# A change to a kernel

A Trainium2 kernel in raw Bass. Each change is traced through the code before it is run; then its result is given, and at the end why.

## The inputs

From the reference program:

~~~python
D_MODEL = 1024
BATCH = 1
SEQ = 256
DEPTH = 2
DEC_BATCH = 8
DEC_SEQ = 16
PAST_LEN = 512
CHUNK = 64
N_A_LAYERS = DEPTH // 2
N_B_LAYERS = DEPTH - N_A_LAYERS
D_FF = 2816
SSM_GROUP = 16
N_GROUPS = D_MODEL // SSM_GROUP
SSM_STATE = 64
DT_MIN = 1e-3
DT_MAX = 1e-1
N_HEADS = 16
HEAD_DIM = D_MODEL // N_HEADS
N_LEFT_CHUNKS = 8
BAND_PAST = N_LEFT_CHUNKS * CHUNK
BAND = (N_LEFT_CHUNKS + 1) * CHUNK
MAX_REL = 128
N_REL = 2 * MAX_REL + 1
EPS = 1e-6
SCALE = HEAD_DIM ** -0.5
NEG_INF = -1e30
kernel_name = 'yoco_s5_chunkband_relbias_encoder_step'
_drawn_inputs = setup_inputs
def setup_inputs(seed: int = 0) -> dict:
    key = jax.random.key(seed)
    ks = jax.random.split(key, 24)
    f32 = jnp.float32
    D = D_MODEL
    def nrm(k, shape, scale):
        return scale * jax.random.normal(k, shape, f32)
    cache_rows = min(BAND_PAST, PAST_LEN)
    ssm_state_shape = (N_A_LAYERS, DEC_BATCH, N_GROUPS, SSM_STATE)
    return {
        'x_prompt': nrm(ks[0], (BATCH, SEQ, D), 1.0),
        'x_sample': nrm(ks[1], (DEC_BATCH, DEC_SEQ, D), 1.0),
        'state_ssm_re': nrm(ks[2], ssm_state_shape, 0.1),
        'state_ssm_im': nrm(ks[3], ssm_state_shape, 0.1),
        'cache_k': nrm(ks[4], (DEC_BATCH, cache_rows, N_HEADS, HEAD_DIM), 1.0),
        'cache_v': nrm(ks[5], (DEC_BATCH, cache_rows, N_HEADS, HEAD_DIM), 1.0),
        'norm_gains': 1.0 + nrm(ks[6], (DEPTH, 6, D), 0.05),
        'ffn1_w_in': nrm(ks[7], (DEPTH, D, 2 * D_FF), D ** -0.5),
        'ffn1_w_out': nrm(ks[8], (DEPTH, D_FF, D), D_FF ** -0.5),
        'ffn2_w_in': nrm(ks[9], (DEPTH, D, 2 * D_FF), D ** -0.5),
        'ffn2_w_out': nrm(ks[10], (DEPTH, D_FF, D), D_FF ** -0.5),
        'ssm_lambda_re': -0.5 * jnp.exp(nrm(ks[11], (N_A_LAYERS, N_GROUPS, SSM_STATE), 0.01)),
        'ssm_lambda_im': math.pi * jnp.broadcast_to(jnp.arange(SSM_STATE, dtype=f32), (N_A_LAYERS, N_GROUPS, SSM_STATE)),
        'ssm_log_step': jax.random.uniform(ks[12], (N_A_LAYERS, N_GROUPS), f32, math.log(DT_MIN), math.log(DT_MAX)),
        'ssm_b_re': nrm(ks[13], (N_A_LAYERS, N_GROUPS, SSM_STATE, SSM_GROUP), (2 * SSM_GROUP) ** -0.5),
        'ssm_b_im': nrm(ks[14], (N_A_LAYERS, N_GROUPS, SSM_STATE, SSM_GROUP), (2 * SSM_GROUP) ** -0.5),
        'ssm_c_re': nrm(ks[15], (N_A_LAYERS, N_GROUPS, SSM_GROUP, SSM_STATE), SSM_STATE ** -0.5),
        'ssm_c_im': nrm(ks[16], (N_A_LAYERS, N_GROUPS, SSM_GROUP, SSM_STATE), SSM_STATE ** -0.5),
        'ssm_d': nrm(ks[17], (N_A_LAYERS, D), 1.0),
        'ssm_w_glu': nrm(ks[18], (N_A_LAYERS, D, 2 * D), D ** -0.5),
        'kv_norm': 1.0 + nrm(ks[19], (D,), 0.05),
        'w_kv': nrm(ks[20], (D, 2 * D), D ** -0.5),
        'attn_w_q': nrm(ks[21], (N_B_LAYERS, D, D), D ** -0.5),
        'attn_w_o': nrm(ks[22], (N_B_LAYERS, D, D), D ** -0.5),
        'attn_rel_bias': nrm(ks[23], (N_B_LAYERS, N_HEADS, N_REL), 0.2),
    }
def setup_inputs(seed=0):
    import zlib
    import numpy as np
    out = dict(_drawn_inputs(seed))
    spreads = {}
    factors = {}
    for name, (base, spread) in spreads.items():
        noise = np.random.default_rng([zlib.crc32(name.encode()), seed]).standard_normal(out[name].shape)
        drawn = base * np.exp(spread * noise) if base else spread * noise
        out[name] = __import__('jax').numpy.asarray(drawn.astype(out[name].dtype))
    for name, factor in factors.items():
        out[name] = (out[name] * factor).astype(out[name].dtype)
    return out
~~~

## The kernel

This version passes the check below. Parts that the changes do not touch are left out, as marked.

~~~python
import math
import numpy as np
import concourse.bass as bass
from concourse import mybir
F32 = mybir.dt.float32
F32R = mybir.dt.float32r
ALU = mybir.AluOpType
ACT = mybir.ActivationFunctionType
AX_X = mybir.AxisListType.X
P = 128
D = 1024
DT = D // P
SEQ = 256
NB = 8
LS = 16
TOK = SEQ + NB * LS
# ... lines 17 to 21 left out
NS = 64
# ... lines 23 to 29 left out
NH = 16
HD = 64
KC = 512
KB = KC // P
KN = KC + LS
NREL = 257
PAD = 128
EPS = 1e-6
SCALE = HD ** -0.5
NEG = -1e30
# ... lines 40 to 42 left out
STAGES = [("in", 22), ("out", 8), ("glu", 8), ("in", 22), ("out", 8), ("kv", 8),
          ("in", 22), ("out", 8), ("q", 4), ("o", 4), ("in", 22), ("out", 8)]
STARTS = [sum(c for _, c in STAGES[:i]) for i in range(len(STAGES) + 1)]
# ... lines 46 to 51 left out
def inputs_of(nc, shapes):
    return {n: nc.dram_tensor(f"in_{n}_dram", s, F32, kind="ExternalInput").ap() for n, s in shapes.items()}
class Link:
    def __init__(self, eng, sem):
        self.eng, self.sem, self.n = eng, sem, 0
    def mark(self, ins):
        self.n += 1
        ins.then_inc(self.sem, 1)
        return self.n
    def settle(self, n=None):
        self.eng.wait_ge(self.sem, self.n if n is None else n)
# ... lines 63 to 65 left out
def build(nc, A, O, scratch):
    base = 16512
    place = {"at": base}
    def sb(name, shape, dt=F32, at=None):
        size = 4 * int(np.prod(shape[1:]))
        if at is None:
            at = place["at"]
            place["at"] += (size + 31) // 32 * 32
        return nc.alloc_sbuf_tensor_at(name, shape, dt, offset=at)
# ... lines 75 to 79 left out
    ident = sb("ident", [P, P])
# ... lines 81 to 83 left out
    consts = sb("consts", [P, 3])
# ... lines 85 to 91 left out
    ffn_temps = place["at"]
# ... lines 93 to 97 left out
    R = place["at"]
# ... lines 99 to 103 left out
    def region(plan, skip=0):
        at = R + 4 * skip
        out = []
        for name, shape, dt in plan:
            out.append(sb(name, shape, dt, at=at))
            at += (4 * int(np.prod(shape[1:])) + 31) // 32 * 32
        assert at <= 229344, (at, name)
        return out
    gain_rows, prow, lstep, table_rev = region([
        ("gain_rows", [112, P], F32), ("prow", [NPAIR, NTAB + 12, P], F32), ("lstep", [NPAIR, 4], F32),
        ("table_rev", [NH, PAD + NREL], F32)], skip=2 * DT * TOK)
    (ssm_t, ssm_m, ssm_ca, ssm_f, ssm_tmp, ssm_e0, ssm_u, b_nat, c_nat, c_z, c_masked, ca_tmp, st_rows, st_in,
     ) = region([
# ... lines 117 to 122 left out
         ("ssm_u", [P, DT, TOK], F32),
# ... lines 124 to 129 left out
         ("st_in", [P, 2, NB, NPAIR], F32)])
    st_out = sb("st_out", [P, 2, NB, NPAIR], at=ffn_temps)
    st_prompt = sb("st_prompt", [P, 2, NPAIR], at=ffn_temps + 4 * 2 * NB * NPAIR)
    ssm_g = y
    gv = y[:].rearrange("p a b -> p (a b)").rearrange("p (r j s q) -> p r j s q", r=2, j=HP, s=NC16)
# ... lines 135 to 152 stand in the diff
    def acc(s, h):
        return psum[:, s + 2 * h, 0:TOK]
    names = """const_landed io_landed const_made gain_rows_t tables_t gains_ready
        w_hi_ready w_lo_ready chunk_done acc_read
        x_transposed x_new x_hi_ready x_lo_ready squared sq_added total_ready std_ready rstd_ready
# ... lines 158 to 169 stand in the diff
        kind = STAGES[stage][0]
        if kind == "in":
            w = {0: A["ffn1_w_in"][0], 3: A["ffn2_w_in"][0], 6: A["ffn1_w_in"][1], 10: A["ffn2_w_in"][1]}[stage]
        elif kind == "out":
            w = {1: A["ffn1_w_out"][0], 4: A["ffn2_w_out"][0], 7: A["ffn1_w_out"][1], 11: A["ffn2_w_out"][1]}[stage]
        else:
            w = {"glu": A["ssm_w_glu"], "q": A["attn_w_q"], "o": A["attn_w_o"]}[kind][0] if kind != "kv" else A["w_kv"]
        if kind in ("in", "glu"):
            v = w.rearrange("(k p) (h n) -> h p k n", p=P, h=2)
            return [v[h][:, :, bass.ts(i, P)] for h in range(2)]
        v = w.rearrange("(k p) n -> p k n", p=P)
        if kind == "out":
            return [v[:, h * (FT // 2):(h + 1) * (FT // 2), bass.ts(i, P)] for h in range(2)]
        return [v[:, h * (DT // 2):(h + 1) * (DT // 2), bass.ts(i, 2 * P)] for h in range(2)]
# ... lines 184 to 205 left out
    with nc.Block() as block:
        @block.sync
        def _(sp):
            def load(dst, src, sem):
                sp.dma_start(dst, src).then_inc(sem, 16)
# ... lines 211 to 223 left out
            def weights(stage, first=0, last=None):
                kind, count = STAGES[stage]
                last = count if last is None else last
                def one(i, s, n, wait):
                    if wait:
                        sp.wait_ge(S["w_lo_ready"], n - 1)
                    for dst, src in zip(weight_slot(w_raw[s], kind), weight_source(stage, i)):
                        sp.dma_start(dst, src).then_inc(w_landed[s], 16)
                n0 = STARTS[stage]
                if n0 + first < 2:
                    for i in range(2):
                        one(i, i, n0 + i, False)
                    first = 2
                if first < last:
                    with sp.Fori(first // 2, last // 2) as turn:
                        i = turn * 2
                        for s in range(2):
                            one(i + s, s, i + (n0 + s), True)
            weights(0, 0, 2)
            sp.wait_ge(S["trp_made"], 1)
            sp.dma_start(scratch["bias"], table_rev[:]).then_inc(S["trp_stored"], 16)
            sp.wait_ge(S["trp_stored"], 16)
            skew = bass.AP(tensor=scratch["bias"].tensor, offset=PAD, ap=[[PAD + NREL, NH], [-1, P], [1, SEQ]])
            sp.dma_start(scratch["tiles"], skew).then_inc(S["trp_stored"], 16)
# ... lines 248 to 250 left out
            sp.wait_ge(S["chunk_done"], STARTS[2])
# ... lines 252 to 254 left out
            load(c_nat[:, 1], A["ssm_c_im"][0].rearrange("(t g) c s -> (g c) t s", g=8), S["ssm_landed"])
            for ri, n in enumerate(("state_ssm_re", "state_ssm_im")):
                load(st_rows[:, ri], A[n][0].rearrange("(t b) (j g) s -> (b j) t (g s)", t=2, g=2), S["ssm_landed"])
            sp.wait_ge(S["sout_ready"], 1)
            for ri, n in enumerate(("ssm_re_s", "ssm_im_s")):
                sp.dma_start(O[n][0].rearrange("(t b) (j g) s -> (b j) t (g s)", t=2, g=2), st_rows[:, ri]).then_inc(S["stored"], 16)
            for ri, n in enumerate(("ssm_re_p", "ssm_im_p")):
                sp.dma_start(O[n][0, 0].rearrange("(j g) s -> j (g s)", g=2), c_masked[0:NPAIR, ri]).then_inc(S["stored"], 16)
            weights(2, 4)
            weights(3)
            weights(4)
            weights(5)
            weights(6, 0, 4)
            sp.wait_ge(S["kv_copied_v"], DT * TT // 4)
            sp.wait_ge(S["kv_copied_a"], DT * TT // 4)
            kvo = [kv_tok[:, :, w * D:(w + 1) * D] for w in range(2)]
            for w, (np_, ns_) in enumerate((("k_p", "k_s"), ("v_p", "v_s"))):
                sp.dma_start(O[np_][0].rearrange("(t p) h d -> p t (h d)", p=P), kvo[w][:, 0:2]).then_inc(S["stored"], 16)
                sp.dma_start(O[ns_].rearrange("b l h d -> (b l) (h d)"), kvo[w][:, 2]).then_inc(S["stored"], 16)
            sp.dma_start(scratch["v"].rearrange("(t p) d -> p t d", p=P), kvo[1]).then_inc(S["stored"], 16)
            sp.dma_start(scratch["kT"].rearrange("p (m t) -> p m t", m=DT), kvT[:, 0:DT, :]).then_inc(S["stored"], 16)
# ... lines 276 to 317 stand in the diff
            ov = x_out[:]
            sp.wait_ge(S["out_copied_v"], TT)
            sp.wait_ge(S["out_copied_a"], TT)
            sp.dma_start(O["y_prompt"][0].rearrange("(t p) d -> p t d", p=P), ov[:, 0:2]).then_inc(S["stored"], 16)
            sp.dma_start(O["y_sample"].rearrange("b l d -> (b l) d"), ov[:, 2]).then_inc(S["stored"], 16)
            sp.wait_ge(S["stored"], 16 * 12)
        @block.scalar
        def _(act):
            link = Link(act, S["act_link"])
            def split_hi(s, n, kind, wait_used):
                act.wait_ge(w_landed[s], ((n - s) * 16) + 32)
                if wait_used:
                    act.wait_ge(S["chunk_done"], n - 1)
                z = slot_size(kind)
                act.activation(w_hi[s][:, 0:z], w_raw[s][:, 0:z], ACT.Copy).then_inc(S["w_hi_ready"], 1)
            def prepare_next(stage, i, s):
                kind, count = STAGES[stage]
                split_hi(s, i + (STARTS[stage] + 2), kind, True)
# ... lines 336 to 352 left out
            def root(j):
# ... lines 354 to 356 left out
                act.activation(std[:], psum[:, TOT, 0:TOK], ACT.Sqrt, bias=consts[:, 0:1], scale=1.0 / D).then_inc(S["std_ready"], 1)
            def split_x(name, col, xn0, norm):
                for m in range(DT):
                    act.wait_ge(S["x_new"], xn0 + m + 1)
                    act.activation(x_hi[:, m, :], x[:, m, :], ACT.Copy, scale=gain(col + m)).then_inc(S["x_hi_ready"], 1)
# ... lines 362 to 368 left out
            def out_step(norm):
                def f(m, s, n):
                    act.wait_ge(S["acc_read"], n + 1)
                    square(y[:, bass.ds(m, 1), :] if not isinstance(m, int) else y[:, m:m + 1, :], m + norm * DT, s)
                return f
            def glu_step(norm):
                def f(m, s, n):
                    act.wait_ge(S["chunk_done"], n + 1)
# ... lines 377 to 379 left out
            def o_step(norm):
                def f(i, s, n):
                    act.wait_ge(S["acc_read"], n + 1)
# ... lines 383 to 397 left out
            act.activation(row[COS], row[ANG], ACT.Sin, bias=consts[0:NPAIR, 1:2], scale=-1.0).then_inc(S["rows_made"], 1)
# ... lines 399 to 410 left out
            for m in range(DT):
                act.wait_ge(S["u_scaled"], m + 1)
                act.activation(ssm_u[:, m, :], scaled[:, m % 2, :], ACT.Copy, scale=gain(gain_col(0, 2, m))).then_inc(S["u_ready"], 1)
            act.wait_ge(S["st_tr"], 1)
            act.activation(st_in[:].rearrange("p r b j -> p (r b j)"), psum[:, 7, :], ACT.Copy).then_inc(S["st_copied"], 1)
            for half in range(2):
                for ri in range(2):
# ... lines 418 to 421 left out
                    act.activation(c_z[:, ri, :], psum[:, 5 + ri, :], ACT.Copy, scale=(1.0, -1.0)[ri]).then_inc(S["cz_ready"], 1)
                for s in range(QL):
                    for ri in range(2):
# ... lines 425 to 427 left out
                        act.activation(ssm_t[:, s, ri, :], psum[:, 5 + ri, :], ACT.Copy).then_inc(S["z_copied"], 1)
                for t2 in range(HT // 2):
                    act.wait_ge(S["f_mm"], half * 2 + t2 + 1)
                    fv = ssm_f[:].rearrange("p r (t j) n -> p t r j n", j=4)
                    for j in range(4):
                        for ri in range(2):
                            src = psum[:, j, 0:4 * NQ].rearrange("p (t r n) -> p r t n", t=2, r=2)[:, ri]
                            act.activation(fv[:, 2 * t2:2 * t2 + 2, ri, j, :], src, ACT.Copy).then_inc(S["f_copied"], 1)
                for t in range(HT):
                    m = half * HT + t
                    act.wait_ge(S["y_mm"], m + 1)
                    act.activation(ssm_u[:, m, :].rearrange("p (n r) -> p n r", r=QL),
                                   psum[:, 5 + t % 2, 0:TOK].rearrange("p (r n) -> p n r", r=QL), ACT.Gelu_apprx_tanh).then_inc(S["y_gelu"], 1)
            act.wait_ge(S["st_tr2"], 1)
            link(act.activation(st_rows[:].rearrange("p r t n -> p (r t n)"), psum[:, 7, :], ACT.Copy))
            act.activation(c_masked[0:NPAIR].rearrange("p r g n -> p (r g n)"), psum[0:NPAIR, 4, 0:2 * P], ACT.Copy).then_inc(S["sout_ready"], 1)
            for m in range(DT):
                act.activation(x_hi[:, m, :], ssm_u[:, m, :], ACT.Copy).then_inc(S["x_hi_ready"], 1)
# ... lines 446 to 455 left out
            act.wait_ge(S["chunk_done"], STARTS[6])
            for m in range(DT):
                act.activation(x_hi[:, m, :], x[:, m, :], ACT.Copy, scale=gain(SPLITS[3] + m)).then_inc(S["x_hi_ready"], 1)
            for g in range(2 * DT * TT // 4):
                if g % 2:
                    act.wait_ge(S["kv_tr"], g + 1)
                    act.activation(kv_dst(g), psum[:, 5 + g % 3, :], ACT.Copy).then_inc(S["kv_copied_a"], 1)
            steps(6, silu_step(2))
            steps(7, out_step(7))
            root(7)
# ... lines 466 to 490 stand in the diff
            steps(9, o_step(9))
            root(9)
            split_x("ffn2b", SPLITS[5], 5 * DT, 10)
            root(10)
            steps(10, silu_step(3))
            steps(11, out_step(11))
            root(11)
            for g in range(2 * TT):
                if g % 2:
                    act.wait_ge(S["out_tr"], g + 1)
                    act.activation(out_dst(g), psum[:, 5 + g % 3, :], ACT.Copy).then_inc(S["out_copied_a"], 1)
        @block.vector
        def _(dve):
            link = Link(dve, S["dve_link"])
            tt, stt, ts = dve.tensor_tensor, dve.scalar_tensor_tensor, dve.tensor_scalar
# ... lines 506 to 524 left out
            def root(j):
                dve.wait_ge(S["std_ready"], j + 1)
                dve.reciprocal(rstd[:], std[:]).then_inc(S["rstd_ready"], 1)
                dve.wait_ge(S["rstd_ready"], j + 1)
            def in_step(t):
                def f(i, s, n):
                    c = t * FT + 1
                    dve.wait_ge(S["chunk_done"], n + 1)
                    tt(gate_s[:], acc(s, 0), rstd[:], ALU.mult).then_inc(S["gate_scaled"], 1)
                    tt(up_s[:], acc(s, 1), rstd[:], ALU.mult).then_inc(S["acc_read"], 1)
                    dve.wait_ge(S["acc_read"], n + 1)
                    dve.wait_ge(S["silu_ready"], i + c)
                    tt(h_full[:], act_s[:], up_s[:], ALU.mult).then_inc(S["h_full_ready"], 1)
                    tt(tile(h_hi, i), act_s[:], up_s[:], ALU.mult).then_inc(S["h_full_ready"], 1)
# ... lines 539 to 542 left out
            def out_step(m, s, n):
                dve.wait_ge(S["chunk_done"], n + 1)
                dve.tensor_copy(tile(y, m), acc(s, 0)).then_inc(S["acc_read"], 1)
            def glu_step(m, s, n):
                dve.wait_ge(S["chunk_done"], n + 1)
                dve.wait_ge(S["sig_ready"], m + 1)
                tt(tile(y, m), acc(s, 0), act_s[:], ALU.mult).then_inc(S["acc_read"], 1)
            def o_step(i, s, n):
                dve.wait_ge(S["chunk_done"], n + 1)
                dve.tensor_copy(tile(y, i * 2), acc(s, 0))
                dve.tensor_copy(tile(y, i * 2 + 1), acc(s, 1)).then_inc(S["acc_read"], 1)
            def scaled_step(dst):
                def f(i, s, n):
                    dve.wait_ge(S["chunk_done"], n + 1)
                    tt(tile(dst, i * 2), acc(s, 0), rstd[:], ALU.mult)
                    tt(tile(dst, i * 2 + 1), acc(s, 1), rstd[:], ALU.mult).then_inc(S["acc_read"], 1)
# ... lines 559 to 588 left out
            dve.tensor_copy(table_rev[:, 0:PAD], table_rev[:, PAD:PAD + 1].broadcast_to([NH, PAD])).then_inc(S["trp_made"], 1)
# ... lines 590 to 665 left out
            for half in range(2):
# ... lines 667 to 674 left out
                for s in range(QL):
# ... lines 676 to 683 left out
                    for g in range(2):
                        rows = slice(g * NS, (g + 1) * NS)
                        link.mark(tt(zn[rows, 0, :, g, :], zt[0][rows], zt[1][rows], ALU.subtract))
                    for g in range(2):
                        rows = slice(g * NS, (g + 1) * NS)
# ... lines 689 to 703 left out
                    dve.tensor_copy(scaled[:, 0, 0:1], consts[:, 0:1]).then_inc(S["m_ready"], 1)
# ... lines 705 to 736 left out
                dve.tensor_copy(scaled[:, 0, 0:1], consts[:, 0:1]).then_inc(S["g_ready"], 1)
# ... lines 738 to 755 left out
                dve.tensor_copy(kv_dst(g), psum[:, 5 + g % 3, :]).then_inc(S["kv_copied_v"], 1)
            dve.wait_ge(S["stored"], 16 * 10)
            steps(6, in_step(2))
            steps(7, out_step)
            root(7)
# ... lines 761 to 796 stand in the diff
                        rows = slice(g * HD, (g + 1) * HD)
# ... lines 798 to 835 stand in the diff
            steps(9, o_step)
            root(9)
            advance(gains, gain_col(1, 3, 0), 4, "ffn2b", SPLITS[5])
            root(10)
            steps(10, in_step(3))
# ... lines 841 to 847 left out
        def _(pool):
            pool.memset(ones[:], 1.0).then_inc(S["const_made"], 1)
            pool.memset(consts[:, 0:1], EPS).then_inc(S["const_made"], 1)
            pool.memset(consts[:, 1:2], math.pi / 2).then_inc(S["const_made"], 1)
            pool.memset(consts[:, 2:3], 0.0).then_inc(S["const_made"], 1)
            pool.wait_ge(S["const_made"], 4)
            def sums(j0, j1):
                def one(j):
# ... lines 856 to 858 left out
                    pool.tensor_tensor(ssum[:], sq[:, 0, :], consts[:, 2:3].broadcast_to([P, TOK]), ALU.add).then_inc(S["sq_added"], 1)
                    for m in range(1, DT):
                        pool.wait_ge(S["squared"], j * DT + (m + 1))
                        pool.wait_ge(S["sq_added"], j * DT + m)
                        pool.tensor_tensor(ssum[:], ssum[:], sq[:, m % 2, :], ALU.add).then_inc(S["sq_added"], 1)
# ... lines 864 to 889 left out
        def _(pe):
            link = Link(pe, S["pe_link"])
            mm, tr = pe.matmul, pe.transpose
            def chunk(stage, s, n, parts=None, gate=None):
# ... lines 894 to 897 left out
                if not isinstance(n, int) or n >= 2:
                    pe.wait_ge(S["acc_read"], n - 1)
# ... lines 900 to 951 left out
            for half in range(2):
# ... lines 953 to 985 left out
                for t2 in range(HT // 2):
                    if half or t2:
                        pe.wait_ge(S["f_copied"], 8 * (half * 2 + t2))
                    for t in range(2):
                        m = t0 + 2 * t2 + t
                        um = ssm_u[:, m, :].rearrange("p (n r) -> p r n", r=QL)
                        for ri in range(2):
                            c = (t * 2 + ri) * NQ
                            for r in range(QL):
                                for j in range(4):
                                    rows = slice(32 * j, 32 * j + 32)
# ... lines 997 to 1001 left out
                for t in range(HT):
# ... lines 1003 to 1005 left out
                    bank = 5 + t % 2
# ... lines 1007 to 1022 left out
            for i in range(4):
                tr(psum[:, 7, i * P:(i + 1) * P], st_out[:].rearrange("p r b j -> p (r b j)")[:, i * P:(i + 1) * P], ident[:])
            for ri in range(2):
                ins = tr(psum[0:NPAIR, TOT, ri * P:(ri + 1) * P], st_prompt[:, ri, :], ident[:])
# ... lines 1027 to 1034 left out
            pe.wait_ge(S["acc_read"], STARTS[6])
            for g in range(2 * DT * TT // 4):
                if g >= 3:
                    pe.wait_ge(S["kv_copied_a" if (g - 3) % 2 else "kv_copied_v"], (g - 3) // 2 + 1)
                for a in range(4):
                    ins = tr(psum[:, 5 + g % 3, a * P:(a + 1) * P], kvT[:, (g % 4) * 4 + a, (g // 4) * P:(g // 4 + 1) * P], ident[:])
                ins.then_inc(S["kv_tr"], 1)
            products(6, x_gate("ffn1b"))
# ... lines 1043 to 1085 stand in the diff
                            n = P if kb < KB else LS
# ... lines 1087 to 1113 stand in the diff
            products(11, (S["h_ready"], 3 * FT + 1))
            total(11)
            for g in range(2 * TT):
                if g < 2:
                    pe.wait_ge(S["x_new"], 6 * DT + 4 * (g + 1))
                if g >= 3:
                    pe.wait_ge(S["out_copied_a" if (g - 3) % 2 else "out_copied_v"], (g - 3) // 2 + 1)
                for a in range(4):
                    m = (g % 2) * 4 + a
                    ins = tr(psum[:, 5 + g % 3, a * P:(a + 1) * P], x[:, m, (g // 2) * P:(g // 2 + 1) * P], ident[:])
                ins.then_inc(S["out_tr"], 1)
_OUTS = [("y_prompt", (1, SEQ, D)), ("y_sample", (NB, LS, D)), ("ssm_re_p", (1, 1, NG, NS)), ("ssm_im_p", (1, 1, NG, NS)),
         ("k_p", (1, SEQ, NH, HD)), ("v_p", (1, SEQ, NH, HD)), ("ssm_re_s", (1, NB, NG, NS)), ("ssm_im_s", (1, NB, NG, NS)),
         ("k_s", (NB, LS, NH, HD)), ("v_s", (NB, LS, NH, HD))]
def kernel(**inputs):
# ... lines 1129 to 1140 left out
    scratch = {"bias": nc.dram_tensor("scratch_bias", [NH, PAD + NREL], F32).ap(),
               "tiles": nc.dram_tensor("scratch_tiles", [NH, P, SEQ], F32).ap(),
               "kT": nc.dram_tensor("scratch_kT", [P, DT * TOK], F32).ap(),
               "v": nc.dram_tensor("scratch_v", [TOK, D], F32).ap()}
# ... lines 1145 to 1147 left out
~~~

## The check

Each version is built for the chip and then run in the instruction-level simulator with its race detector on. The run must end, and the outputs must be finite and agree with the reference within bounds. A version can fail by a data race, a semaphore race, a deadlock, NaN or inf, wrong values, a read of memory that it has not written, or a refusal by the build. The simulator fills memory that was never written with NaN and refuses most reads of bytes that still belong to an earlier tile.

## Change 1, to the kernel above

~~~diff
--- before.py
+++ after.py
@@ -135,18 +135,19 @@
     kvT = sb("kvT", [P, 2 * DT, TOK], at=R + 2 * 4 * DT * TOK)
     kv_tok = sb("kv_tok", [P, TT, 2 * D], at=R + 2 * 4 * DT * TOK + 4 * 2 * DT * TOK)
     qT = y
-    (k_raw, prob, probT, oT, v_raw, kT, q_blk, bias_s, row_s) = region([
-        ("k_raw", [P, KB, D], F32), ("prob", [P, 2, KN], F32), ("probT", [P, 2, (KB + 1) * P], F32),
-        ("oT", [P, DT, TOK], F32), ("v_raw", [P, KB + 1, D], F32), ("kT", [P, DT, KN], F32),
-        ("q_blk", [P, DT, 2, LS], F32), ("bias_s", [P, 2, KN], F32), ("row_s", [P, 2, 4], F32)])
-    at = R
+    k_raw, v_raw, kT, oT = region([("k_raw", [P, KB, D], F32), ("v_raw", [P, KB + 1, D], F32), ("kT", [P, DT, KN], F32),
+                                   ("oT", [P, DT, TOK], F32)], skip=2 * DT * TOK)
+    bias_s = sb("bias_s", [P, 2, KN], at=ffn_temps)
+    prob, probT, q_blk, row_s = region([("prob", [P, 2, KN], F32), ("probT", [P, 2, (KB + 1) * P], F32),
+                                        ("q_blk", [P, DT, 2, LS], F32), ("row_s", [P, 2, 4], F32)])
+    at = R + 2 * 4 * DT * TOK
     kTp = sb("kTp", [P, 2, SEQ], at=at)
     v_p = sb("v_p", [P, 2, 2, P], at=at + 2048)
-    bias_p = sb("bias_p", [P, 2, 2, SEQ], at=at + 4096)
-    prob_p = sb("prob_p", [P, 2, 3 * P], at=at + 10240)
-    probT_p = sb("probT_p", [P, 2, 3 * P], at=at + 13312)
-    row_p = sb("row_p", [P, 2, 8], at=at + 16384)
-    q_p = sb("q_p", [P, 2, SEQ], at=at + 16512)
+    bias_p = sb("bias_p", [P, 2, 2, 3 * P], at=at + 4096)
+    probT_p = sb("probT_p", [P, 2, 3 * P], at=at + 10240)
+    q_p = sb("q_p", [P, 2, SEQ], at=at + 13312)
+    row_p = sb("row_p", [P, 2, 2, 6], at=at + 15360)
+    prob_p = sb("prob_p", [P, 2, 2, 3 * P], at=ffn_temps)
     x_out = sb("x_out", [P, TT, D], at=R)
     psum = nc.alloc_psum_tensor("psum", [P, 8, 512], F32)
     TOT = 4
@@ -158,12 +159,13 @@
         exp_in sin_in scaled_ready gate_scaled silu_ready h_full_ready h_ready sig_ready kv_done kv_tr kv_copied_v kv_copied_a stored
         ssm_landed rows_made rows_raw tab_tr u_scaled u_ready cz_masked cz_tr cz_ready zn_ready z_tr z_copied m_mm m_ready ca_ready
         f_mm f_copied st_tr st_copied g_ready y_mm y_gelu st_tr2 sout_ready
-        trp_made trp_stored bias_landed bias_ready att_free k_used v_used v_landed kn_landed kt_tr kt_copied_v kt_copied_a q_ready pt4_copied soft_made recip_made qp_ready psoft_made precip_made bias_masked
+        trp_made trp_stored bias_landed bias_ready att_free k_used v_used kn_landed kt_tr kt_copied_v kt_copied_a q_ready pt4_copied soft_made recip_made qp_ready psoft_made precip_made bias_masked
         scored soft_in exped prob_ready p_tr pt_copied pv_done o_ready
         pp_free bp_used pscored psoft pexped pprob pp_tr ppt_copied ppv po_ready att_done
         out_tr out_copied_v out_copied_a dve_link act_link pool_link pe_link""".split()
     S = {n: nc.alloc_semaphore(n) for n in names}
     w_landed = [nc.alloc_semaphore(f"w_landed{s}") for s in range(2)]
+    v_landed = [nc.alloc_semaphore(f"v_landed{s}") for s in range(2)]
     k_landed = [nc.alloc_semaphore(f"k_landed{s}") for s in range(KB)]
     p_landed = [nc.alloc_semaphore(f"p_landed{s}") for s in range(2)]
     def weight_source(stage, i):
@@ -276,42 +278,56 @@
             weights(6, 4)
             weights(7)
             weights(8)
-            weights(9)
             sp.wait_ge(S["stored"], 16 * 10)
             sp.wait_ge(S["trp_stored"], 32)
-            sp.wait_ge(S["chunk_done"], STARTS[9])
+            sp.wait_ge(S["chunk_done"], STARTS[8])
             tb = scratch["tiles"]
-            for h in range(NH):
-                load(bias_s[(h % 8) * LS:(h % 8 + 1) * LS, h // 8, 384:KN], tb[h, 0:LS, 0:KN - 384], S["bias_landed"])
             ks = A["cache_k"].rearrange("b (t p) h d -> (b t) p (h d)", p=P)
             vs = A["cache_v"].rearrange("b (t p) h d -> b p t (h d)", p=P)
             kTs = scratch["kT"].rearrange("p (m t) -> p m t", m=DT)
-            def stream_loads(b):
+            def load_k(b, first=False):
                 for kb in range(KB):
-                    if not isinstance(b, int):
+                    if not first:
                         sp.wait_ge(S["kt_tr"], b * 8 + (2 * kb - 6))
                     sp.dma_start(k_raw[:, kb, :], ks[bass.ds(b * KB + kb, 1)].rearrange("o p d -> (o p) d")).then_inc(k_landed[kb], 16)
-                if not isinstance(b, int):
-                    sp.wait_ge(S["pv_done"], b * 2)
+            def load_new_k(b, first=False):
+                if not first:
+                    sp.wait_ge(S["scored"], b * 2)
                 sp.dma_start(kT[:, :, KC:KN], kTs[:, :, bass.ds(b * LS + SEQ, LS)]).then_inc(S["kn_landed"], 16)
-                sp.dma_start(v_raw[:, 0:KB, :], vs[bass.ds(b, 1)].rearrange("o p t d -> (o p) t d")).then_inc(S["v_landed"], 16)
-                sp.dma_start(v_raw[0:LS, KB, :], scratch["v"][bass.ds(b * LS + SEQ, LS), :]).then_inc(S["v_landed"], 16)
-            stream_loads(0)
-            with sp.Fori(1, NB) as b:
-                stream_loads(b)
-            sp.wait_ge(S["o_ready"], 2 * NB + 1)
+            def load_v(b, first=False):
+                for hh in range(2):
+                    cols = slice(hh * 512, (hh + 1) * 512)
+                    if not first:
+                        sp.wait_ge(S["pv_done"], b * 2 + (hh - 1))
+                    sp.dma_start(v_raw[:, 0:KB, cols], vs[bass.ds(b, 1), :, :, cols].rearrange("o p t d -> (o p) t d")).then_inc(v_landed[hh], 16)
+                    sp.dma_start(v_raw[0:LS, KB, cols], scratch["v"][bass.ds(b * LS + SEQ, LS), cols]).then_inc(v_landed[hh], 16)
+            load_k(0, True)
+            load_new_k(0, True)
+            for h in range(NH):
+                load(bias_s[(h % 8) * LS:(h % 8 + 1) * LS, h // 8, 384:KN], tb[h, 0:LS, 0:KN - 384], S["bias_landed"])
+            load_v(0, True)
+            weights(9)
+            load_k(1)
+            with sp.Fori(1, NB - 1) as b:
+                load_new_k(b)
+                load_k(b + 1)
+                load_v(b)
+            load_new_k(NB - 1)
+            load_v(NB - 1)
+            sp.wait_ge(S["kt_tr"], 8 * NB)
             kp = scratch["kT"].rearrange("p (m t) -> m p t", m=DT)
             vp = scratch["v"][0:SEQ, :].rearrange("(t p) (m n) -> m p t n", p=P, n=P)
             def prompt_loads(j, s):
                 load(kTp[:, s, :], kp[bass.ds(j, 1)].rearrange("o p t -> (o p) t")[:, 0:SEQ], p_landed[s])
                 load(v_p[:, s], vp[bass.ds(j, 1)].rearrange("o p t n -> (o p) t n"), p_landed[s])
-                load(bias_p[:, s], tb[bass.ds(j * 2, 2)].rearrange("h r k -> r h k"), p_landed[s])
+                load(bias_p[:, s, :, 0:P], tb[bass.ds(j * 2, 2), :, P:2 * P].rearrange("h r k -> r h k"), p_landed[s])
+                load(bias_p[:, s, :, P:3 * P], tb[bass.ds(j * 2, 2)].rearrange("h r k -> r h k"), p_landed[s])
             for s in range(2):
                 prompt_loads(s, s)
             with sp.Fori(1, DT // 2) as turn:
                 j = turn * 2
                 for s in range(2):
-                    sp.wait_ge(S["po_ready"], (j + (s - 1)) * 2)
+                    sp.wait_ge(S["ppv"], (j + (s - 1)) * 2)
                     prompt_loads(j + s, s)
             weights(10)
             weights(11)
@@ -466,25 +482,60 @@
             split_x("q", SPLITS[4], 4 * DT, 8)
             root(8)
             steps(8, nothing)
-            with act.Fori(0, NB) as b:
-                for kb in range(KB):
-                    act.wait_ge(S["kt_tr"], b * 8 + (2 * kb + 2))
-                    act.activation(kT[:, 4:8, kb * P:(kb + 1) * P], psum[:, 6, :].rearrange("p (a c) -> p a c", c=P), ACT.Copy).then_inc(S["kt_copied_a"], 1)
+            def copy_kt(b, kb):
+                act.wait_ge(S["kt_tr"], b * 8 + (2 * kb + 2))
+                act.activation(kT[:, 4:8, kb * P:(kb + 1) * P], psum[:, 5 + 2 * (kb % 2), :].rearrange("p (a c) -> p a c", c=P),
+                               ACT.Copy).then_inc(S["kt_copied_a"], 1)
+            def stream(b, more):
                 for hh in range(2):
                     act.wait_ge(S["soft_in"], b * 2 + (hh + 1))
                     act.activation(prob[:, hh, :], prob[:, hh, :], ACT.Exp, bias=row_s[:, hh, 0:1],
                                    accum_out=row_s[:, hh, 1:2]).then_inc(S["exped"], 1)
+                    if more:
+                        act.wait_ge(S["scored"], b * 2 + 2)
+                        copy_kt(b + 1, hh)
+                if more:
+                    copy_kt(b + 1, 2)
                 for hh in range(2):
                     act.wait_ge(S["p_tr"], b * 2 + (hh + 1))
-                    act.activation(probT[:, hh, 0:KC], psum[:, 7, :], ACT.Copy).then_inc(S["pt_copied"], 1)
-            with act.Fori(0, DT) as j:
+                    act.activation(probT[:, hh, 0:KC], psum[:, 2 * hh, :], ACT.Copy).then_inc(S["pt_copied"], 1)
+                if more:
+                    copy_kt(b + 1, 3)
+            for kb in range(KB):
+                copy_kt(0, kb)
+            with act.Fori(0, NB - 1) as b:
+                stream(b, True)
+            stream(NB - 1, False)
+            def copy_q(j, s):
+                act.activation(q_p[:, s:s + 1, :], qT[:, bass.ds(j, 1), 0:SEQ], ACT.Copy).then_inc(S["qp_ready"], 1)
+            def exps(j, s):
                 for hh in range(2):
                     act.wait_ge(S["psoft"], j * 2 + (hh + 1))
                     for T in range(2):
                         c0, c1 = ((0, P), (P, 3 * P))[T]
-                        ins = act.activation(prob_p[:, hh, c0:c1], prob_p[:, hh, c0:c1], ACT.Exp, bias=row_p[:, hh, T:T + 1],
-                                             accum_out=row_p[:, hh, 2 + T:3 + T])
+                        ins = act.activation(prob_p[:, s, hh, c0:c1], prob_p[:, s, hh, c0:c1], ACT.Exp, bias=row_p[:, s, hh, T:T + 1],
+                                             accum_out=row_p[:, s, hh, 2 + T:3 + T])
                     ins.then_inc(S["pexped"], 1)
+            def pair(j, s, more, more_q):
+                for hh in range(2):
+                    act.wait_ge(S["pp_tr"], j * 2 + (hh + 1))
+                    act.activation(probT_p[:, hh, :], psum[:, 4 + hh, 0:3 * P], ACT.Copy).then_inc(S["ppt_copied"], 1)
+                if more:
+                    exps(j + 1, 1 - s)
+                if more_q:
+                    copy_q(j + 2, s)
+                for hh in range(2):
+                    rows = slice(hh * HD, (hh + 1) * HD)
+                    act.wait_ge(S["ppv"], j * 2 + (hh + 1))
+                    act.activation(oT[rows, bass.ds(j, 1), 0:SEQ], psum[rows, 6 + hh, 0:SEQ].unsqueeze(1), ACT.Copy).then_inc(S["po_ready"], 1)
+            for s in range(2):
+                copy_q(s, s)
+            exps(0, 0)
+            with act.Fori(0, DT // 2 - 1) as turn:
+                for s in range(2):
+                    pair(turn * 2 + s, s, True, True)
+            pair(DT - 2, 0, True, False)
+            pair(DT - 1, 1, False, False)
             act.wait_ge(S["po_ready"], 2 * DT)
             for m in range(DT):
                 act.activation(x_hi[:, m, :], oT[:, m, :], ACT.Copy).then_inc(S["x_hi_ready"], 1)
@@ -761,36 +812,38 @@
             advance(half_gains, gain_col(1, 1, 0), 3, "q", SPLITS[4])
             root(8)
             steps(8, scaled_step(qT))
-            link(dve.memset(q_blk[:], 0.0))
-            dve.tensor_copy(row_s[:, 0, 3:4], consts[:, 0:1]).then_inc(S["scored"], 1)
-            dve.wait_ge(S["bias_landed"], 16 * NH)
-            for hh in range(2):
-                link.mark(dve.tensor_copy(bias_s[:, hh, 0:384], bias_s[:, hh, 384:385].broadcast_to([P, 384])))
-            link.settle()
-            dve.tensor_copy(row_s[:, 1, 3:4], consts[:, 0:1]).then_inc(S["o_ready"], 1)
-            with dve.Fori(0, NB) as b:
-                dve.wait_ge(S["scored"], b * 2 + 1)
+            def copy_q(b):
                 for g in range(2):
                     rows = slice(g * HD, (g + 1) * HD)
                     ins = dve.tensor_copy(q_blk[rows, :, g, :], qT[rows, :, bass.ds(b * LS + SEQ, LS)])
                 ins.then_inc(S["q_ready"], 1)
-                for kb in range(KB):
-                    dve.wait_ge(S["kt_tr"], b * 8 + (2 * kb + 1))
-                    dve.tensor_copy(kT[:, 0:4, kb * P:(kb + 1) * P], psum[:, 5, :].rearrange("p (a c) -> p a c", c=P)).then_inc(S["kt_copied_v"], 1)
-                for hh in range(2):
-                    dve.wait_ge(S["scored"], b * 2 + (hh + 2))
+            def copy_kt(b, kb):
+                dve.wait_ge(S["kt_tr"], b * 8 + (2 * kb + 1))
+                dve.tensor_copy(kT[:, 0:4, kb * P:(kb + 1) * P],
+                                psum[:, 4 + 2 * (kb % 2), :].rearrange("p (a c) -> p a c", c=P)).then_inc(S["kt_copied_v"], 1)
+            def stream(b, more):
+                for hh in range(2):
+                    dve.wait_ge(S["scored"], b * 2 + (hh + 1))
                     sc = psum[:, 2 * hh:2 * hh + 2, :].rearrange("p a b -> p (a b)")[:, 0:KN]
                     stt(prob[:, hh, :], sc, SCALE, bias_s[:, hh, :], ALU.mult, ALU.add).then_inc(S["soft_made"], 1)
                     dve.wait_ge(S["soft_made"], b * 2 + (hh + 1))
                     dve.tensor_reduce(row_s[:, hh, 0:1], prob[:, hh, :], AX_X, ALU.max, negate=True).then_inc(S["soft_in"], 1)
-                for hh in range(2):
+                if more:
+                    copy_q(b + 1)
+                for hh in range(2):
+                    if more:
+                        copy_kt(b + 1, hh)
                     dve.wait_ge(S["exped"], b * 2 + (hh + 1))
                     dve.reciprocal(row_s[:, hh, 2:3], row_s[:, hh, 1:2]).then_inc(S["recip_made"], 1)
                     dve.wait_ge(S["recip_made"], b * 2 + (hh + 1))
                     ts(prob[:, hh, :], prob[:, hh, :], row_s[:, hh, 2:3], None, ALU.mult).then_inc(S["prob_ready"], 1)
+                if more:
+                    copy_kt(b + 1, 2)
                 for hh in range(2):
                     dve.wait_ge(S["p_tr"], b * 2 + (hh + 1))
-                    dve.tensor_copy(probT[0:LS, hh, KC:KC + P], psum[0:LS, TOT, 0:P]).then_inc(S["pt4_copied"], 1)
+                    dve.tensor_copy(probT[0:LS, hh, KC:KC + P], psum[0:LS, 2 * hh + 1, 2 * P:3 * P]).then_inc(S["pt4_copied"], 1)
+                if more:
+                    copy_kt(b + 1, 3)
                 for hh in range(2):
                     dve.wait_ge(S["pv_done"], b * 2 + (hh + 1))
                     for g in range(2):
@@ -798,38 +851,44 @@
                         src = psum[rows, 2 * hh + 1, P:2 * P].rearrange("p (a g i) -> p a g i", g=2, i=LS)[:, :, g, :]
                         ins = dve.tensor_copy(oT[rows, 4 * hh:4 * hh + 4, bass.ds(b * LS + SEQ, LS)], src)
                     ins.then_inc(S["o_ready"], 1)
-            with dve.Fori(0, DT // 2) as turn:
-                jj = turn * 2
+            link(dve.memset(q_blk[:], 0.0))
+            copy_q(0)
+            for kb in range(KB):
+                copy_kt(0, kb)
+            dve.wait_ge(S["bias_landed"], 16 * NH)
+            for hh in range(2):
+                link.mark(dve.tensor_copy(bias_s[:, hh, 0:384], bias_s[:, hh, 384:385].broadcast_to([P, 384])))
+            link.settle()
+            with dve.Fori(0, NB - 1) as b:
+                stream(b, True)
+            stream(NB - 1, False)
+            def soft(j, s):
+                dve.wait_ge(p_landed[s], (j - s) * 32 + 64)
+                link_masked = [dve.memset(bias_p[0:HD, s, :, c * P - HD:c * P], NEG) for c in (1, 3)]
+                link_masked[-1].then_inc(S["bias_masked"], 1)
+                dve.wait_ge(S["bias_masked"], j + 1)
+                for hh in range(2):
+                    dve.wait_ge(S["pscored"], j * 2 + (hh + 1))
+                    stt(prob_p[:, s, hh, :], psum[:, 2 * s + hh, 0:3 * P], SCALE, bias_p[:, s, hh, :], ALU.mult,
+                        ALU.add).then_inc(S["psoft_made"], 1)
+                    dve.wait_ge(S["psoft_made"], j * 2 + (hh + 1))
+                    dve.tensor_reduce(row_p[:, s, hh, 0:1], prob_p[:, s, hh, 0:P], AX_X, ALU.max, negate=True)
+                    dve.tensor_reduce(row_p[:, s, hh, 1:2], prob_p[:, s, hh, P:3 * P], AX_X, ALU.max, negate=True).then_inc(S["psoft"], 1)
+            def pair(j, s, more):
+                for hh in range(2):
+                    dve.wait_ge(S["pexped"], j * 2 + (hh + 1))
+                    dve.reciprocal(row_p[:, s, hh, 4:6], row_p[:, s, hh, 2:4]).then_inc(S["precip_made"], 1)
+                    dve.wait_ge(S["precip_made"], j * 2 + (hh + 1))
+                    ts(prob_p[:, s, hh, 0:P], prob_p[:, s, hh, 0:P], row_p[:, s, hh, 4:5], None, ALU.mult)
+                    ts(prob_p[:, s, hh, P:3 * P], prob_p[:, s, hh, P:3 * P], row_p[:, s, hh, 5:6], None, ALU.mult).then_inc(S["pprob"], 1)
+                if more:
+                    soft(j + 1, 1 - s)
+            soft(0, 0)
+            with dve.Fori(0, DT // 2 - 1) as turn:
                 for s in range(2):
-                    dve.tensor_copy(q_p[:, s:s + 1, :], qT[:, bass.ds(jj + s, 1), 0:SEQ]).then_inc(S["qp_ready"], 1)
-                    dve.wait_ge(p_landed[s], jj * 24 + 48)
-                    dve.memset(bias_p[0:HD, s, :, SEQ - HD:SEQ], NEG).then_inc(S["bias_masked"], 1)
-                    dve.wait_ge(S["bias_masked"], jj + (s + 1))
-                    for hh in range(2):
-                        c = 2 * s + hh
-                        dve.wait_ge(S["pscored"], jj * 2 + (c + 1))
-                        stt(prob_p[:, hh, 0:P], psum[:, hh, 0:P], SCALE, bias_p[:, s, hh, P:2 * P], ALU.mult, ALU.add)
-                        stt(prob_p[:, hh, P:3 * P], psum[:, hh, P:3 * P], SCALE, bias_p[:, s, hh, :], ALU.mult,
-                            ALU.add).then_inc(S["psoft_made"], 1)
-                        dve.wait_ge(S["psoft_made"], jj * 2 + (c + 1))
-                        dve.tensor_reduce(row_p[:, hh, 0:1], prob_p[:, hh, 0:P], AX_X, ALU.max, negate=True)
-                        dve.tensor_reduce(row_p[:, hh, 1:2], prob_p[:, hh, P:3 * P], AX_X, ALU.max, negate=True).then_inc(S["psoft"], 1)
-                    for hh in range(2):
-                        c = 2 * s + hh
-                        dve.wait_ge(S["pexped"], jj * 2 + (c + 1))
-                        dve.reciprocal(row_p[:, hh, 4:6], row_p[:, hh, 2:4]).then_inc(S["precip_made"], 1)
-                        dve.wait_ge(S["precip_made"], jj * 2 + (c + 1))
-                        ts(prob_p[:, hh, 0:P], prob_p[:, hh, 0:P], row_p[:, hh, 4:5], None, ALU.mult)
-                        ts(prob_p[:, hh, P:3 * P], prob_p[:, hh, P:3 * P], row_p[:, hh, 5:6], None, ALU.mult).then_inc(S["pprob"], 1)
-                    for hh in range(2):
-                        c = 2 * s + hh
-                        dve.wait_ge(S["pp_tr"], jj * 2 + (c + 1))
-                        dve.tensor_copy(probT_p[:, hh, :], psum[:, 2 + hh, 0:3 * P]).then_inc(S["ppt_copied"], 1)
-                    for hh in range(2):
-                        c = 2 * s + hh
-                        rows = slice(hh * HD, (hh + 1) * HD)
-                        dve.wait_ge(S["ppv"], jj * 2 + (c + 1))
-                        dve.tensor_copy(oT[rows, bass.ds(jj + s, 1), 0:SEQ], psum[rows, 5 + hh, 0:SEQ].unsqueeze(1)).then_inc(S["po_ready"], 1)
+                    pair(turn * 2 + s, s, True)
+            pair(DT - 2, 0, True)
+            pair(DT - 1, 1, False)
             for m in range(DT):
                 dve.wait_ge(S["x_hi_ready"], split_base["o"] + m + 1)
                 tt(x_lo[:, m, :], oT[:, m, :], x_hi[:, m, :].bitcast(F32), ALU.subtract).then_inc(S["x_lo_ready"], 1)
@@ -1043,43 +1102,43 @@
             products(7, (S["h_ready"], 2 * FT + 1))
             total(7)
             products(8, x_gate("q"), 8)
-            with pe.Fori(0, NB) as b:
-                for kb in range(KB):
-                    for g in range(2):
-                        if g == 0:
-                            pe.wait_ge(k_landed[kb], b * 16 + 16)
-                        if kb:
-                            pe.wait_ge(S["kt_copied_a" if g else "kt_copied_v"], b * KB + kb)
-                        elif g == 0:
-                            pe.wait_ge(S["acc_read"], STARTS[9])
-                        for a in range(4):
-                            c = (g * 4 + a) * P
-                            ins = tr(psum[:, 5 + g, a * P:(a + 1) * P], k_raw[:, kb, c:c + P], ident[:])
-                        ins.then_inc(S["kt_tr"], 1)
+            def transpose_k(b, kb, first=False):
+                for g in range(2):
+                    if g == 0:
+                        pe.wait_ge(k_landed[kb], b * 16 + 16)
+                    if not first or kb >= 2:
+                        pe.wait_ge(S["kt_copied_a" if g else "kt_copied_v"], b * KB + (kb - 1))
+                    for a in range(4):
+                        c = (g * 4 + a) * P
+                        ins = tr(psum[:, 4 + 2 * (kb % 2) + g, a * P:(a + 1) * P], k_raw[:, kb, c:c + P], ident[:])
+                    ins.then_inc(S["kt_tr"], 1)
+            def stream(b, more):
                 for n in ("kt_copied_a", "kt_copied_v"):
                     pe.wait_ge(S[n], b * KB + KB)
                 pe.wait_ge(S["kn_landed"], b * 16 + 16)
                 pe.wait_ge(S["q_ready"], b + 1)
-                pe.wait_ge(S["o_ready"], b * 2 + 1)
-                for hh in range(2):
+                for hh in range(2):
+                    pe.wait_ge(S["o_ready"], b * 2 + hh)
                     for a in range(4):
                         lhs = q_blk[:, 4 * hh + a].rearrange("p g i -> p (g i)")
                         rows = slice(32 * a, 32 * a + 32)
                         mm(psum[rows, 2 * hh, :], lhs, kT[:, 4 * hh + a, 0:KC], start=True, stop=True)
                         ins = mm(psum[rows, 2 * hh + 1, 0:LS], lhs, kT[:, 4 * hh + a, KC:KN], start=True, stop=True)
                     ins.then_inc(S["scored"], 1)
+                if more:
+                    for kb in range(KB - 1):
+                        transpose_k(b + 1, kb)
                 for hh in range(2):
                     pe.wait_ge(S["prob_ready"], b * 2 + (hh + 1))
-                    if hh:
-                        pe.wait_ge(S["pt_copied"], b * 2 + 1)
-                        pe.wait_ge(S["pt4_copied"], b * 2 + 1)
                     for kb in range(KB):
-                        tr(psum[:, 7, kb * P:(kb + 1) * P], prob[:, hh, kb * P:(kb + 1) * P], ident[:])
-                    tr(psum[0:LS, TOT, 0:P], prob[:, hh, KC:KN], ident[:]).then_inc(S["p_tr"], 1)
-                pe.wait_ge(S["v_landed"], b * 32 + 32)
+                        tr(psum[:, 2 * hh, kb * P:(kb + 1) * P], prob[:, hh, kb * P:(kb + 1) * P], ident[:])
+                    tr(psum[0:LS, 2 * hh + 1, 2 * P:3 * P], prob[:, hh, KC:KN], ident[:]).then_inc(S["p_tr"], 1)
+                if more:
+                    transpose_k(b + 1, KB - 1)
                 for hh in range(2):
                     pe.wait_ge(S["pt_copied"], b * 2 + (hh + 1))
                     pe.wait_ge(S["pt4_copied"], b * 2 + (hh + 1))
+                    pe.wait_ge(v_landed[hh], b * 32 + 32)
                     for a in range(4):
                         c = (4 * hh + a) * P
                         for kb in range(KB + 1):
@@ -1087,27 +1146,43 @@
                             ins = mm(psum[:, 2 * hh + 1, P + 32 * a:P + 32 * a + 32], v_raw[0:n, kb, c:c + P],
                                      probT[0:n, hh, kb * P + 32 * a:kb * P + 32 * a + 32], start=(kb == 0), stop=(kb == KB))
                     ins.then_inc(S["pv_done"], 1)
-            with pe.Fori(0, DT // 2) as turn:
-                jj = turn * 2
+            pe.wait_ge(S["acc_read"], STARTS[9])
+            for kb in range(KB):
+                transpose_k(0, kb, True)
+            with pe.Fori(0, NB - 1) as b:
+                stream(b, True)
+            stream(NB - 1, False)
+            def score(j, s):
+                pe.wait_ge(p_landed[s], (j - s) * 32 + 64)
+                pe.wait_ge(S["qp_ready"], j + 1)
+                for hh in range(2):
+                    rows = slice(hh * HD, (hh + 1) * HD)
+                    bank = 2 * s + hh
+                    mm(psum[:, bank, 0:P], q_p[rows, s, 0:P], kTp[rows, s, 0:P], start=True, stop=True)
+                    mm(psum[:, bank, P:3 * P], q_p[rows, s, P:2 * P], kTp[rows, s, :], start=True, stop=True).then_inc(S["pscored"], 1)
+            def pair(j, s, more, first=False):
+                if more:
+                    score(j + 1, 1 - s)
+                for hh in range(2):
+                    pe.wait_ge(S["pprob"], j * 2 + (hh + 1))
+                    for a in range(3):
+                        ins = tr(psum[:, 4 + hh, a * P:(a + 1) * P], prob_p[:, s, hh, a * P:(a + 1) * P], ident[:])
+                    ins.then_inc(S["pp_tr"], 1)
+                for hh in range(2):
+                    rows = slice(hh * HD, (hh + 1) * HD)
+                    pe.wait_ge(S["po_ready"], j * 2 + hh)
+                    pe.wait_ge(S["ppt_copied"], j * 2 + (hh + 1))
+                    mm(psum[rows, 6 + hh, 0:P], v_p[:, s, 0, rows], probT_p[:, hh, 0:P], start=True, stop=True)
+                    mm(psum[rows, 6 + hh, P:2 * P], v_p[:, s, 0, rows], probT_p[:, hh, P:2 * P], start=True, stop=False)
+                    mm(psum[rows, 6 + hh, P:2 * P], v_p[:, s, 1, rows], probT_p[:, hh, 2 * P:3 * P], start=False,
+                       stop=True).then_inc(S["ppv"], 1)
+            pe.wait_ge(S["o_ready"], 2 * NB)
+            score(0, 0)
+            with pe.Fori(0, DT // 2 - 1) as turn:
                 for s in range(2):
-                    pe.wait_ge(p_landed[s], jj * 24 + 48)
-                    pe.wait_ge(S["qp_ready"], jj + (s + 1))
-                    for hh in range(2):
-                        rows = slice(hh * HD, (hh + 1) * HD)
-                        mm(psum[:, hh, 0:P], q_p[rows, s, 0:P], kTp[rows, s, 0:P], start=True, stop=True)
-                        mm(psum[:, hh, P:3 * P], q_p[rows, s, P:2 * P], kTp[rows, s, :], start=True, stop=True).then_inc(S["pscored"], 1)
-                    for hh in range(2):
-                        pe.wait_ge(S["pprob"], jj * 2 + (2 * s + hh + 1))
-                        for a in range(3):
-                            ins = tr(psum[:, 2 + hh, a * P:(a + 1) * P], prob_p[:, hh, a * P:(a + 1) * P], ident[:])
-                        ins.then_inc(S["pp_tr"], 1)
-                    for hh in range(2):
-                        rows = slice(hh * HD, (hh + 1) * HD)
-                        pe.wait_ge(S["ppt_copied"], jj * 2 + (2 * s + hh + 1))
-                        mm(psum[rows, 5 + hh, 0:P], v_p[:, s, 0, rows], probT_p[:, hh, 0:P], start=True, stop=True)
-                        mm(psum[rows, 5 + hh, P:2 * P], v_p[:, s, 0, rows], probT_p[:, hh, P:2 * P], start=True, stop=False)
-                        mm(psum[rows, 5 + hh, P:2 * P], v_p[:, s, 1, rows], probT_p[:, hh, 2 * P:3 * P], start=False,
-                           stop=True).then_inc(S["ppv"], 1)
+                    pair(turn * 2 + s, s, True)
+            pair(DT - 2, 0, True)
+            pair(DT - 1, 1, False)
             products(9, x_gate("o"))
             total(9)
             products(10, x_gate("ffn2b"), 10)
~~~

### Trace

1. The hunks, in order.
 - Buffers: `k_raw, v_raw, kT, oT` start at R+24576. `prob, probT, q_blk, row_s` start at R. `bias_s` and `prob_p` sit at `ffn_temps`, and the prompt tiles lie inside `k_raw`.
 - Names: `v_landed` becomes two semaphores.
 - Sync queue: loads start at `STARTS[8]`, `weights(9)` moves after them, and K, new K and V are loaded separately. Each prompt slot gets four DMAs.
 - Scalar: K copies read banks 5 and 7, `probT` comes from banks 0 and 2, and it now copies `q_p`, `probT_p` and `oT` for the prompt.
 - Vector: K copies read banks 4 and 6, the next batch's work moves into `stream`, and two seeding increments (`scored`, `o_ready`) go.
 - PE: `transpose_k` uses banks 4 to 7, `stream` has a wait on `o_ready` inside `hh`, and `score` and `pair` are pipelined.

2. Space. `k_raw` 16384, `v_raw` 20480, `kT` 16896 and `oT` 12288 bytes end at R+90624. `prob` 4224, `probT` 5120, `q_blk` 1024 and `row_s` 32 end at R+10400, below R+24576. The prompt tiles end at offset 15360+96 = 15456, inside the 16384 bytes of `k_raw`. `prob_p` takes 2·2·384·4 = 6144 bytes at `ffn_temps`; the tiles declared there are left out, so what the overlay meets before R cannot be settled.

3. Are the early loads safe against stage 7? `sp.wait_ge(S["chunk_done"], STARTS[8])` means that every stage 7 product is done, and `stored` at 160 covers the ten earlier stores, `scratch["kT"]` and `scratch["v"]` included. Whether stage 8's normalisation uses bytes under `bias_s` rests on left-out declarations. `q_blk` and `prob` at R are written after `steps(8, scaled_step(qT))`, hence after stage 8's last product.

4. Does moving `weights(9)` starve stage 8? The loads before it, `load_k(0, True)`, `load_new_k(0, True)`, the bias loads and `load_v(0, True)`, carry no wait. `weights(9)` then asks for `w_lo_ready` up to the second chunk of its own stage, which Vector's `steps(8, scaled_step(qT))` provides. It closes.

5. K stream. `load_k(1)` waits for `kt_tr` ≥ 8+2kb-6: 2, 4, 6, 8, that is, batch 0's own blocks. At b=4 the loop calls `load_k(5)`, which waits for 34, 36, 38, 40, batch 4's blocks. `transpose_k(b, kb)` waits for b·4+kb-1 copies, the copy of the block two earlier that used the same banks. At b=0 the first two blocks skip it, and `acc_read` at `STARTS[9]` precedes them. Vector reads bank 4 or 6, Scalar 5 or 7, matching `4 + 2 * (kb % 2) + g`.

6. V stream. `load_v(b)` waits for `pv_done` ≥ 2b-1 then 2b, the previous batch's same half. Each half adds 32 per batch, matching `b * 32 + 32`. `load_new_k(b)` waits for `scored` ≥ 2b, the last reads of the previous columns. These close.

7. First trip of PE's `stream`, b=0. It waits for `kt_copied_a` and `kt_copied_v` ≥ 4, which `copy_kt(0, kb)` supplies on both engines. `kn_landed` ≥ 16 comes from `load_new_k(0, True)`. `q_ready` ≥ 1 comes from `copy_q(0)`. Then, inside `for hh in range(2)`, stands `pe.wait_ge(S["o_ready"], b * 2 + hh)`.
 For hh=0 it asks for 0 and passes; the matmuls to banks 0 and 1 run and `scored` becomes 1.
 For hh=1 it asks for `o_ready` ≥ 1. Who supplies 1?

8. Increments of `o_ready` after the change. The old seed, `dve.tensor_copy(row_s[:, 1, 3:4], consts[:, 0:1]).then_inc(S["o_ready"], 1)`, is removed. The remaining one is in Vector's `stream`, `ins.then_inc(S["o_ready"], 1)`, behind `dve.wait_ge(S["pv_done"], b * 2 + (hh + 1))`. So the first increment needs `pv_done` ≥ 1.
 `pv_done` is incremented by PE at the end of `stream(0)`, after the `hh=1` scores on the same queue.

9. Can Vector reach it another way? Vector at b=0 waits for `scored` ≥ 1, makes `prob[:, 0]`, then waits for `scored` ≥ 2, which PE gives only after hh=1's matmuls. Scalar does exp for hh=0, then waits for `scored` ≥ 2 in `if more`. The sync queue reaches `load_new_k(1)`, which also waits for `scored` ≥ 2. All four queues stand still. Could an unprinted line add to `o_ready`? The Vector and Scalar programs between stage 8 and stage 9 are printed in full, and those before them would have to seed the output counter without a reason in the old code: the old PE waited for `b * 2 + 1` with exactly one seed, and the old sync queue for `2 * NB + 1`. The new PE's closing `pe.wait_ge(S["o_ready"], 2 * NB)` agrees with no seed.
 The banks that hh=1 overwrites at b are free at `o_ready` = 2b, since batch b-1 brings the count to exactly that; 2b+1 belongs to batch b itself. The cycle holds on every schedule.

10. Prompt part, briefly. `p_landed[s]` gains 64 per use, and `(j - s) * 32 + 64` gives 64, 128, 192, 256. Masked columns 64:128 and 320:384 match the rearranged bias. The similar wait `pe.wait_ge(S["po_ready"], j * 2 + hh)` at hh=1 asks for the current pair's hh=0 copy; Scalar gives that after `ppv` ≥ 2j+1, which PE has already incremented, and its preceding `exps(j + 1)` rests on scores issued earlier. So there it only stalls. The two forms differ because `pv_done` of hh=0 comes after all scores, whereas `ppv` of hh=0 comes before the wait.

11. Weighing. The certain fault is PE's wait for `o_ready` ≥ 1 at b=0, hh=1, against a count that can only leave 0 after that same queue goes on. The open overlay at `ffn_temps` is only a possible race, on lines not printed. The forecast is that the run stops in the first attention batch, with PE, Vector, Scalar and the sync queue all waiting.

Verdict before the run: it deadlocks (chance of passing: 3 in 100).

### Result

The version deadlocked.

~~~text
DeadlockException: Deadlock detected!
simulate(): machine quiescent with 40 timeline(s) still parked — deadlock:
  core 0 I-3568: parked on SemWait { wait: SyncWait { sync_type: semaphore, id: 175, ant_name: Some("scored"), wait_mode: sem_ge_reg, wait_value: None, wait_reg: Some("DVE_tmp_3565") }, receive_overhead_ns: 7 }
  core 0 I-4265: parked on SemWait { wait: SyncWait { sync_type: semaphore, id: 114, ant_name: Some("squared"), wait_mode: sem_ge_reg, wait_value: None, wait_reg: Some("Pool_tmp_4262") }, receive_overhead_ns: 35 }
  core 0 I-7594: parked on SemWait { wait: SyncWait { sync_type: semaphore, id: 182, ant_name: Some("o_ready"), wait_mode: sem_ge_reg, wait_value: None, wait_reg: Some("PE_tmp_7591") }, receive_overhead_ns: 29 }
[cut]
~~~

## Trying a fix

Steps 7 to 9 found this fault. In the message, I-7594 is PE's wait for `o_ready` and I-3568 Vector's for `scored`; `squared` is a Pool wait, and the list is cut. A repair must ask for `b * 2`, which batch b-1 completes.

~~~diff
--- before.py
+++ after.py
@@ -1118,6 +1118,6 @@
                 pe.wait_ge(S["kn_landed"], b * 16 + 16)
                 pe.wait_ge(S["q_ready"], b + 1)
-                for hh in range(2):
-                    pe.wait_ge(S["o_ready"], b * 2 + hh)
+                pe.wait_ge(S["o_ready"], b * 2)
+                for hh in range(2):
                     for a in range(4):
                         lhs = q_blk[:, 4 * hh + a].rearrange("p g i -> p (g i)")
~~~

Batch 0 now asks for 0, and batch b asks for the two copies per earlier batch, so banks 1 and 3 have been read before new scores overwrite them. The next `o_ready` increment still follows this wait through `pv_done`. The prompt wait on `po_ready` can stay: its supplier needs only work already issued. The main risk is the overlay at `ffn_temps`, loaded from `STARTS[8]`, whose neighbours are not printed; a pass is still likelier. Chance of passing: 86 in 100.

The patched version passed the check.

The pass confirms that `b * 2` ends the deadlock; it does not prove the `ffn_temps` overlay, and no chip ran it. The patch adds no order: the failing version already asked for `b * 2` in the first half, and only the second half's target drops. "must ask for `b * 2`" is too strong: the second half needs 2b, but the first needs only 2b-1. So the first half's scores still wait for the second half's `oT` copy without need. The prompt wait on `po_ready`, which can only stall, could likewise ask for less.

## Why change 1 failed

Before the change, a seed increment of `o_ready` and one wait for `b * 2 + 1` ahead of the `hh` loop asked only for earlier batches. The rule comes from the code: a queue cannot wait on a count that needs its own later instruction. A chip would hang too (not run); the Trainium skill's "Debugging Trainium Hangs" lists unsatisfiable semaphore waits as a cause.

The trace in hindsight. Steps 7 to 9 decided it and hold: a target of 1 against a count of 0, with `pv_done` behind the blocked wait. Recounted and holding: `kt_tr` targets 2, 4, 6, 8; 34 to 40 for batch 5's loads; 64 per `p_landed` use; 90624 and 10400 bytes. Step 10 found that the prompt wait on `po_ready` only stalls; the failing run never reached it, and the patched version passed with it unchanged. Step 9's exclusion of another seed leaned partly on left-out lines, and the result settles it. Steps 2 and 3 left the overlay at `ffn_temps` open; the patched version keeps that layout and passed the check, which settles nothing about the chip.

To carry over. When a counter's seed, a wait's target or a wait's place changes, compute each target from the first trip on and check that the increment meeting it does not depend, directly or through other queues, on a later instruction of the waiting queue.
